# A change to a kernel

A Trainium2 kernel in Tile. Each change is traced through the code before it is run; then its result is given, and at the end why.

## The inputs

From the reference program:

~~~python
D_MODEL = 1024
BATCH = 1
SEQ = 256
DEPTH = 2
MIX_WIDTH = D_MODEL
GM_HEADS = 4
GM_WIDTH = MIX_WIDTH // 2
GM_HEAD_DIM = GM_WIDTH // GM_HEADS
GM_CHUNK = 128
GLA_HEADS = 4
GLA_WIDTH = MIX_WIDTH - GM_WIDTH
GLA_DV = GLA_WIDTH // GLA_HEADS
GLA_KEY_WIDTH = GLA_WIDTH // 2
GLA_DK = GLA_KEY_WIDTH // GLA_HEADS
GLA_GATE_RANK = 16
GLA_TAU = 16.0
GLA_CHUNK = 64
IN_COLS = 2 * GM_WIDTH + 2 * GLA_KEY_WIDTH + 2 * GLA_WIDTH + GLA_GATE_RANK
D_FF = 2816
N_EXPERTS = 8
TOP_K = 2
D_FF_EXPERT = 3584
N_DENSE = (DEPTH + 1) // 2
N_MOE = DEPTH // 2
LN_EPS = 1e-5
RMS_EPS = 1e-6
DEEPNORM_ALPHA = (2 * DEPTH) ** 0.25
DEEPNORM_BETA = (8 * DEPTH) ** -0.25
kernel_name = 'hybrid_gmlp_gla_deepnorm_moe'
_drawn_inputs = setup_inputs
def setup_inputs(seed: int = 0) -> dict:
    key = jax.random.key(seed)
    ks = jax.random.split(key, 22)
    nrm = jax.random.normal
    f32 = jnp.float32
    D = D_MODEL
    return {
        'x': nrm(ks[0], (BATCH, SEQ, D), f32),
        'w_in': nrm(ks[1], (DEPTH, D, IN_COLS), f32) * D ** -0.5,
        'gm_ws': nrm(ks[2], (DEPTH, GM_HEADS, GM_CHUNK, GM_CHUNK), f32) * GM_CHUNK ** -0.5,
        'gm_bs': 1.0 + 0.1 * nrm(ks[3], (DEPTH, GM_HEADS, GM_CHUNK), f32),
        'gm_ln_g': 1.0 + 0.1 * nrm(ks[4], (DEPTH, GM_WIDTH), f32),
        'gm_ln_b': 0.02 * nrm(ks[5], (DEPTH, GM_WIDTH), f32),
        'gla_wa2': nrm(ks[6], (DEPTH, GLA_GATE_RANK, GLA_KEY_WIDTH), f32) * GLA_GATE_RANK ** -0.5,
        'gla_ba': 0.1 * nrm(ks[7], (DEPTH, GLA_KEY_WIDTH), f32),
        'gla_norm_g': 1.0 + 0.1 * nrm(ks[8], (DEPTH, GLA_WIDTH), f32),
        'w_out': nrm(ks[9], (DEPTH, MIX_WIDTH, D), f32) * MIX_WIDTH ** -0.5 * DEEPNORM_BETA,
        'ln_mix_g': 1.0 + 0.1 * nrm(ks[10], (DEPTH, D), f32),
        'ln_mix_b': 0.02 * nrm(ks[11], (DEPTH, D), f32),
        'ffn_w_gate': nrm(ks[12], (N_DENSE, D, D_FF), f32) * D ** -0.5,
        'ffn_w_up': nrm(ks[13], (N_DENSE, D, D_FF), f32) * D ** -0.5,
        'ffn_w_down': nrm(ks[14], (N_DENSE, D_FF, D), f32) * D_FF ** -0.5 * DEEPNORM_BETA,
        'router_w': nrm(ks[15], (N_MOE, D, N_EXPERTS), f32) * D ** -0.5,
        'exp_w_gate': nrm(ks[16], (N_MOE, N_EXPERTS, D, D_FF_EXPERT), f32) * D ** -0.5,
        'exp_w_up': nrm(ks[17], (N_MOE, N_EXPERTS, D, D_FF_EXPERT), f32) * D ** -0.5,
        'exp_w_down': nrm(ks[18], (N_MOE, N_EXPERTS, D_FF_EXPERT, D), f32) * D_FF_EXPERT ** -0.5 * DEEPNORM_BETA,
        'ln_ffn_g': 1.0 + 0.1 * nrm(ks[19], (DEPTH, D), f32),
        'ln_ffn_b': 0.02 * nrm(ks[20], (DEPTH, D), f32),
    }
def setup_inputs(seed=0):
    import zlib
    import numpy as np
    out = dict(_drawn_inputs(seed))
    spreads = {}
    factors = {'gm_ln_b': 8.0, 'gla_ba': 5.099}
    for name, (base, spread) in spreads.items():
        noise = np.random.default_rng([zlib.crc32(name.encode()), seed]).standard_normal(out[name].shape)
        drawn = base * np.exp(spread * noise) if base else spread * noise
        out[name] = __import__('jax').numpy.asarray(drawn.astype(out[name].dtype))
    for name, factor in factors.items():
        out[name] = (out[name] * factor).astype(out[name].dtype)
    return out
~~~

## The kernel

This version passes the check below. Parts that the changes do not touch are left out, as marked.

~~~python
from contextlib import ExitStack
import concourse.bass as bass
import concourse.tile as tile
from concourse import mybir
from concourse.masks import make_identity
from concourse._compat import with_exitstack
F32 = mybir.dt.float32
F32R = mybir.dt.float32r
I32 = mybir.dt.int32
ET = mybir.EngineType
AF = mybir.ActivationFunctionType
ALU = mybir.AluOpType
AX = mybir.AxisListType
P = 128
D = 1024
KT = D // P
DEPTH = 2
H = 4
FF = 2816
FE = 3584
NE = 8
ALPHA = float((2 * DEPTH) ** 0.25)
LN_EPS = 1e-5
RMS_EPS = 1e-6
TAU = 16.0
NS = 16
NX = 4
NR = 6
NQ = 3
NC = 5
HALF = 64
LEAD_E = 12
@with_exitstack
def trunk(ctx: ExitStack, tc: tile.TileContext, x, w_in, gm_ws, gm_bs, gm_ln_g, gm_ln_b, gla_wa2, gla_ba,
          gla_norm_g, w_out, ln_mix_g, ln_mix_b, ffn_g, ffn_u, ffn_d, router_w, exp_g, exp_u, exp_d,
          ln_ffn_g, ln_ffn_b, out):
    nc = tc.nc
    x = x[0]
    out = out[0]
    const = ctx.enter_context(tc.tile_pool(name="const", bufs=1))
    wt = ctx.enter_context(tc.tile_pool(name="wt", bufs=1))
    act = ctx.enter_context(tc.tile_pool(name="act", bufs=2))
    mix_only = ctx.enter_context(ExitStack())
    mix = mix_only.enter_context(tc.tile_pool(name="mix", bufs=1))
    ps_y = ctx.enter_context(tc.tile_pool(name="psy", bufs=4, space=bass.MemoryType.PSUM))
    ps_w = ctx.enter_context(tc.tile_pool(name="psw", bufs=4, space=bass.MemoryType.PSUM))
    def f4(name, dt=F32, shape=(P, D)):
        return act.tile(list(shape), dt, tag="f4", name=name, bufs=2)
    def s2(name, dt=F32, shape=(P, 512)):
        return act.tile(list(shape), dt, tag="s2", name=name, bufs=6)
    def s1(name, dt=F32, shape=(P, 256)):
        return mix.tile(list(shape), dt, tag="s1", name=name, bufs=7)
    def m2(name, shape=(P, 512)):
        return mix.tile(list(shape), F32, tag="m2", name=name, bufs=5)
    def tiny(name, n, dt=F32):
        return act.tile([P, n], dt, tag="tiny", name=name, bufs=7, padded_shape=[P, 32])
    def psy(name, shape=(P, 512), dt=F32):
        return ps_y.tile(list(shape), dt, tag="y", name=name)
    def psw(name, shape=(P, 512), dt=F32):
        return ps_w.tile(list(shape), dt, tag="w", name=name)
# ... lines 61 to 63 left out
    warm = const.tile([P, 1], F32, name="warm")
    nc.vector.memset(warm, 0.0)
    nc.scalar.activation(warm, warm, AF.Gelu)
    ident = const.tile([P, P], F32, name="ident")
# ... lines 68 to 78 left out
    cmask = mix.tile([P, 2], F32, name="cmask")
# ... lines 80 to 82 left out
    tri_r = mix.tile([P, P], F32R, name="tri_r")
    nc.vector.tensor_copy(tri_r, tri)
    suf_r = mix.tile([P, P], F32R, name="suf_r")
    nc.vector.tensor_copy(suf_r, suf)
    cind_r = mix.tile([P, 2], F32R, name="cind_r")
    nc.vector.tensor_scalar(cind_r, cmask, 1.0 / TAU, None, op0=ALU.mult)
    mask_i = tri_r.bitcast(I32)
    mhalf = const.tile([P, 4], F32, name="mhalf")
# ... lines 91 to 93 left out
    for tb in range(2):
        t = mix.tile([P, 2, 2, P], F32, name=f"qbd{tb}")
        nc.gpsimd.memset(t, 0.0)
        qbd.append(t)
        t = mix.tile([P, H, P], F32, name=f"scT{tb}")
# ... lines 99 to 102 left out
    class Stream:
        def __init__(self):
            self.plan, self.index, self.parts, self.raw, self.held = [], {}, {}, {}, {}
            self.loaded = self.split = self.freed = 0
            self.whole = set()
            self.hold = False
            self.cap = 1000
            self.now = self.at = 0
            self.lead, self.reserve = 12, NR
        def add(self, key, src, a, b, pieces=1, ticks=4, whole=False):
            self.index[key] = len(self.plan)
            if whole:
                self.whole.add(self.index[key])
            self.plan.append((src, a, b, pieces, self.at))
            self.at += ticks
        def cols(self, key, w, c0, n, pieces=(1, 1), ticks=None, whole=()):
            v = w[:, c0:c0 + n].rearrange("(k p) n -> p k n", p=P)
            kk = 2048 // n
            for u in range(KT // kk):
                self.add((*key, u), v[:, u * kk:u * kk + kk, :], kk, n, pieces[u] if kk > 2 else 1, ticks or kk,
                         u in whole)
        def rows(self, key, w, r0, ticks=4, pieces=1, order="(k p) n -> p k n"):
            self.add(key, w[r0:r0 + 256, :].rearrange(order, p=P), 2, D, pieces, ticks)
        def slot(self, name, dt, a, b):
            n = idle.pop(0)
            t = room[n].tile([P, 2048], dt, tag=f"w{n}", name=name)
            return t[:, 0:a * b].rearrange("p (a b) -> p a b", a=a), n
        def load(self):
            i = self.loaded
            src, a, b, pieces, _ = self.plan[i]
            self.raw[i] = r, _ = self.slot(f"r{i}", F32, a, b)
            n = a // pieces
            for q in range(0, a, n):
                nc.sync.dma_start(r[:, q:q + n, :], src[:, q:q + n, :])
            self.loaded += 1
        def convert(self):
            for _ in self.converting():
                pass
# ... lines 141 to 161 left out
        def pump(self, most=100, lead=None):
            lead = lead or self.lead
            while True:
                while self.loaded < len(self.plan) and (
                        len(idle) > 1 + max(0, self.freed + self.reserve - self.split)):
                    self.load()
                if not most or self.split >= min(self.cap, len(self.plan)) or len(idle) < 2:
                    break
                if self.plan[self.split][4] > self.now + lead:
                    break
                self.convert()
                most -= 1
        def get(self, key):
            i = self.index[key]
            while self.split <= i:
                self.convert()
            return self.parts[i]
        def drop(self, key):
            i = self.index[key]
            if i not in self.whole:
                sh, sl = self.held[i]
                self.held[i] = sh,
                idle.append(sl)
        def free(self, key):
            assert self.index[key] == self.freed, (key, self.index[key], self.freed)
            self.parts.pop(self.freed)
            idle.extend(self.held.pop(self.freed))
            self.freed += 1
    W = Stream()
    class Task:
        def __init__(self, gen):
            self.gen, self.wait, self.over = gen, 0, False
            side.append(self)
            self.step()
        def step(self):
            try:
                self.wait = next(self.gen)
            except StopIteration:
                self.over = True
        def finish(self):
            while not self.over:
                self.step()
    side = []
    def tick(n=1):
        for _ in range(n):
            for t in list(side):
                if not t.over:
                    t.wait -= 1
                    if t.wait <= 0:
                        t.step()
            side[:] = [t for t in side if not t.over]
            W.now += 1
            W.pump(0 if W.hold else 100)
    def mm3(ps, xh, xl, wh, wl, start, stop):
        nc.tensor.matmul(ps, xh, wh, start=start, stop=False)
        nc.tensor.matmul(ps, xh, wl, start=False, stop=False)
        nc.tensor.matmul(ps, xl, wh, start=False, stop=stop)
    def split(dst_h, dst_l, src):
        nc.scalar.activation(dst_h, src, AF.Copy)
        nc.vector.tensor_tensor(dst_l, src, dst_h.bitcast(F32), op=ALU.subtract)
    def bcast(v, n):
        return v.rearrange("(o n) -> o n", o=1).broadcast_to([P, n])
    def load_gb(g, b, nm):
        r = []
        for v, n in ((g, "g"), (b, "b")):
            r.append([])
            for hf in range(2):
                t = s2(f"{n}{nm}{hf}")
                nc.gpsimd.dma_start(t, bcast(v[hf * 512:hf * 512 + 512], 512))
                r[-1].append(t)
        return r
    def rsqrt(dst, src, eps, n):
        nc.vector.tensor_scalar(dst, src, eps, None, op0=ALU.add)
        nc.gpsimd.tensor_tensor(dst, dst, mhalf[:, 0:n], op=ALU.pow)
    def norm(y, st, gt, bt, nm):
        mv = tiny(f"mv{nm}", 2)
        nc.vector.bn_aggr(mv, st)
        rs = tiny(f"rs{nm}", 1)
        rsqrt(rs, mv[:, 1:2], LN_EPS, 1)
        for hf in range(2):
            s = slice(hf * 512, hf * 512 + 512)
            nc.vector.scalar_tensor_tensor(y[:, s], y[:, s], mv[:, 0:1], gt[hf], op0=ALU.subtract, op1=ALU.mult)
            nc.vector.scalar_tensor_tensor(y[:, s], y[:, s], rs, bt[hf], op0=ALU.mult, op1=ALU.add)
    def x_parts(nm):
        return [act.tile([P, KT, P], F32R, tag=f"x{i}", name=f"x{i}{nm}", bufs=1) for i in "hl"]
    def slot_parts(nm):
        t = wt.tile([P, 2048], F32R, tag=f"w{NS + NX}", name=f"x{nm}").rearrange("p (i k n) -> p i k n", i=2, k=KT)
        return t[:, 0], t[:, 1]
    def to_T(tb, nm, xT):
        xh, xl = x_parts(f"{nm}{tb}") if tb == 0 else slot_parts(f"{nm}{tb}")
        xT[tb] = xh, xl
        for hf in range(2):
            tp = psw(f"tp{nm}{tb}{hf}", (P, 4, P))
            for j in range(4):
                c = (hf * 4 + j) * P
                nc.tensor.transpose(tp[:, j, :], xf[tb][:, c:c + P], ident)
            split(xh[:, hf * 4:hf * 4 + 4, :], xl[:, hf * 4:hf * 4 + 4, :], tp)
            if hf == 0:
                yield 1
    def ln_T(py, tb, gb, nm, xT, lag, release):
        W.hold = True
        st = tiny(f"st{nm}{tb}", 12)
# ... lines 264 to 275 left out
    def boundary(mm, py, gb, nm, xT, lead, release=True):
        W.lead = 100
        mm(0)
        W.lead = lead
        t0 = Task(ln_T(py, 0, gb, nm, xT, 9, False))
        mm(1)
        t0.finish()
        return Task(ln_T(py, 1, gb, nm, xT, 10, release))
    def products(keys, xT, n, nm, done, ready=None, paired=False):
        if paired:
            for i, key in enumerate(keys):
                ps = [psw(f"{nm}{i}{tb}") for tb in range(2)]
                for u in range(2):
                    wh, wl = W.get((*key, u))
                    for tb in range(2):
                        xh, xl = xT[tb]
                        for j in range(4):
                            k = 4 * u + j
                            mm3(ps[tb], xh[:, k, :], xl[:, k, :], wh[:, j, :], wl[:, j, :], k == 0, k == KT - 1)
                            tick()
                        if u == 1:
                            done(i, tb, ps[tb])
                    W.free((*key, u))
            return
        for tb in range(2):
            if tb == 1 and ready is not None:
                ready.finish()
            for i, key in enumerate(keys):
                p = psw(f"{nm}{i}{tb}")
                kk = 2048 // n
                for u in range(KT // kk):
                    wh, wl = W.get((*key, u))
                    xh, xl = xT[tb]
                    for j in range(kk):
                        k = u * kk + j
                        mm3(p[:, 0:n], xh[:, k, :], xl[:, k, :], wh[:, j, :], wl[:, j, :], k == 0, k == KT - 1)
                        tick()
                    if tb == 1:
                        W.free((*key, u))
                done(i, tb, p)
    def transposed_parts(sg, nm, kt):
        tp = psw(f"th{nm}", (P, 4, P))
        for j in range(kt):
            nc.tensor.transpose(tp[:, j, :], sg[:, j * P:(j + 1) * P], ident)
        ch = mix.tile([P, 4, P], F32R, tag="ch", name=f"ch{nm}", bufs=4)
        cl = mix.tile([P, 4, P], F32R, tag="cl", name=f"cl{nm}", bufs=4)
        split(ch[:, 0:kt, :], cl[:, 0:kt, :], tp[:, 0:kt, :])
        return ch, cl
    def row_mm(py, key, ck, cl, first, last):
        wh, wl = W.get(key)
        for j in range(2):
            for hf in range(2):
                s = slice(hf * 512, hf * 512 + 512)
                mm3(py[hf], ck[:, j, :], cl[:, j, :], wh[:, j, s], wl[:, j, s], first and j == 0, last and j == 1)
            tick(2)
    was, wa2 = [], []
    def thin(ps, w2, xT_tb, n):
        xh, xl = xT_tb
        for k in range(KT):
            nc.tensor.matmul(ps, w2[:, k, :], xh[:, k, :], start=k == 0, stop=False)
            nc.tensor.matmul(ps[0:n, :], w2[:, k, 0:n], xl[:, k, :], start=False, stop=k == KT - 1)
    stage = mix.tile([P, P], F32, name="stage")
    nc.gpsimd.memset(stage, 0.0)
    cols = const.tile([P, H * DEPTH], F32, name="cols")
    def column_vectors():
        stp = psy("stp", (P, P))
        nc.tensor.transpose(stp, stage, ident)
        nc.vector.tensor_copy(cols, stp[:, 0:H * DEPTH])
    def bs_col(l, h):
        return cols[:, H * l + h:H * l + h + 1]
    def small_weights(l, queue, lag):
        t = s2(f"wa{l}", F32, (P, KT, 16))
        queue.dma_start(t, w_in[l, :, 2560:2576].rearrange("(k p) n -> p k n", p=P))
        t2 = mix.tile([33, 256], F32, tag="wa2", name=f"wa2_{l}")
        for i in range(2):
            queue.dma_start(t2[i * 16:i * 16 + 16, :], gla_wa2[l])
        queue.dma_start(t2[32:33, :], gla_ba[l:l + 1, :])
        w2 = mix.tile([P, KT, 32], F32R, tag="wa", name=f"wa{l}")
        yield lag
        split(w2[:, :, 0:16], w2[:, :, 16:32], t)
        was.append(w2)
        wa2.append(t2)
    rw = const.tile([P, KT, 2 * NE], F32R, name="rw")
    def router_weights():
        t = s2("rws", F32, (P, KT, NE))
        nc.gpsimd.dma_start(t, router_w[0].rearrange("(k p) n -> p k n", p=P))
        yield 40
        split(rw[:, :, 0:NE], rw[:, :, NE:2 * NE], t)
# ... lines 364 to 380 left out
    def mixer_small(l, queue):
        gmg = m2(f"gmg{l}")
        gmb = m2(f"gmb{l}")
        wsn = m2(f"wsn{l}", (P, H, P))
        ngb = m2(f"ngb{l}")
        queue.dma_start(gmg, bcast(gm_ln_g[l], 512))
        queue.dma_start(gmb, bcast(gm_ln_b[l], 512))
        queue.dma_start(wsn, gm_ws[l].rearrange("h t s -> t h s"))
        queue.dma_start(ngb, bcast(gla_norm_g[l], 512))
        nc.gpsimd.affine_select(wsn, wsn, pattern=[[0, H], [-1, P]], compare_op=ALU.is_ge, fill=0.0, base=0,
                                channel_multiplier=1)
        return gmg, gmb, wsn, ngb
    def mixer(l, xT, small, ready, nxT):
# ... lines 394 to 397 left out
        tasks = {}
        def gated(i, tb, p):
            if i == 0:
                tasks["gv", tb] = Task(gated_v(tb, p))
            else:
                tasks["gu", tb] = Task(gated_u(tb, p))
# ... lines 404 to 437 left out
        def gated_u(tb, p):
            gu = s2(f"gu{l}{tb}")
            nc.scalar.activation(gu, p, AF.Gelu)
            yield 1
            tasks["gv", tb].finish()
            for h in range(H):
                s = slice(h * P, (h + 1) * P)
                nc.vector.scalar_tensor_tensor(gu[:, s], pms[tb][:, h, :], bs_col(l, h), gu[:, s],
                                               op0=ALU.add, op1=ALU.mult)
            yield 8
            cat[tb][0] = transposed_parts(gu, f"a{l}{tb}", 4)
# ... lines 449 to 451 left out
        def attend(i, tb, p):
            if i == 0:
                pqk[tb] = p
            else:
                vs[tb] = s2(f"v{l}{tb}")
                nc.scalar.activation(vs[tb], p, AF.Copy)
        def attention():
# ... lines 459 to 528 left out
            S = [None] * 4
# ... lines 530 to 576 left out
        def out_gate(i, tb, p):
            tasks["og", tb] = Task(gate_o(tb, p))
        def gate_o(tb, p):
            sg = s2(f"sg{l}{tb}")
            nc.scalar.activation(sg, p, AF.Silu)
            tasks["att"].finish()
            nc.vector.tensor_tensor(sg, ons[tb].rearrange("p a b -> p (a b)"), sg, op=ALU.mult)
            yield 5
            cat[tb][1] = transposed_parts(sg, f"b{l}{tb}", 4)
# ... lines 586 to 592 left out
        py = [[psy(f"wo{l}{tb}{hf}") for hf in range(2)] for tb in range(2)]
        def out_mm(u, tb):
            tasks["gu", tb].finish()
            if u >= 2:
                tasks["og", tb].finish()
            ch, cl = cat[tb][u // 2]
            s = slice(2 * (u % 2), 2 * (u % 2) + 2)
            row_mm(py[tb], ("wo", l, u), ch[:, s, :], cl[:, s, :], u == 0, u == 3)
            if tb == 1:
                W.free(("wo", l, u))
# ... lines 603 to 606 left out
    def silu(p, nm, n=512):
        sg = s2(f"sg{nm}")
        nc.scalar.activation(sg[:, 0:n], p[:, 0:n], AF.Silu)
        return sg
    def times(sg, p, n=512):
        nc.vector.tensor_tensor(sg[:, 0:n], p[:, 0:n], sg[:, 0:n], op=ALU.mult)
    GROUPS = [(c, min(512, FF - c)) for c in range(0, FF, 512)]
    def ffn_plan():
        for g, (c0, n) in enumerate(GROUPS):
            W.cols(("fg", g), ffn_g[0], c0, n)
            W.cols(("fu", g), ffn_u[0], c0, n)
            W.at += 16
            if 0 < g < len(GROUPS) - 1:
                for u in range(2):
                    W.rows(("fd", 2 * g - 2 + u), ffn_d[0], ((g - 1) * 2 + u) * 256, 8)
        for u in range(FF // 256 - 3, FF // 256):
            W.rows(("fd", u), ffn_d[0], u * 256)
        W.at += 12
    def ffn(xT, ready, nxT, between):
        nu = FF // 256
        py = [[psy(f"fy{tb}{hf}") for hf in range(2)] for tb in range(2)]
        hT = {}
        def down(u, tb):
            if (u // 2, tb, 0) in hT:
                hT[u // 2, tb, 0].finish()
            ch, cl = hT[u // 2, tb]
            s = slice(2 * (u % 2), 2 * (u % 2) + 2)
            row_mm(py[tb], ("fd", u), ch[:, s, :], cl[:, s, :], u == 0, u == nu - 1)
            if tb == 1:
                W.free(("fd", u))
        for g, (c0, n) in enumerate(GROUPS):
            pgs = {}
            def finish(tb, pu, g=g, n=n):
                sg = silu(pgs[tb], f"f{g}{tb}", n)
                times(sg, pu, n)
                yield 4
                hT[g, tb] = transposed_parts(sg, f"f{g}{tb}", n // P)
            def done(i, tb, p):
                if i == 0:
                    pgs[tb] = p
                else:
                    hT[g, tb, 0] = Task(finish(tb, p))
# ... lines 649 to 658 left out
    def groups(e):
        n = [512, 1024, 1024, 1024]
        if e == NE - 1:
            n.reverse()
        return [(sum(n[:g]), n[g]) for g in range(len(n))]
    NG = len(groups(0))
    def gate_units(e, g):
        return [("eg", e, g, u) for u in range(groups(e)[g][1] // 256)]
    def up_units(e, g):
        return [("eu", e, g, u) for u in range(groups(e)[g][1] // 256)]
    def down_units(e, g):
        return [("ed", e, g, u) for u in range(groups(e)[g][1] // 256)]
    PAIRS = "(p k) n -> p k n"
    def moe_plan():
        prev = None
        for e in range(NE):
            for g, (c0, n) in enumerate(groups(e)):
                W.cols(("eg", e, g), exp_g[0, e], c0, n, ticks=4, whole=(0,) if e + g else ())
                W.cols(("eu", e, g), exp_u[0, e], c0, n, ticks=4)
                if e + g == 0:
                    W.at += 16
                if prev:
                    down_plan(*prev)
                prev = e, g
        down_plan(*prev, pieces=2)
    def down_plan(e, g, pieces=1):
        for key in down_units(e, g):
            W.rows(key, exp_d[0, e], groups(e)[g][0] + key[-1] * 256, pieces=pieces, order=PAIRS)
    def moe_constants():
        iota = const.tile([P, P], F32, name="iota")
        nc.gpsimd.iota(iota, pattern=[[1, P]], base=0, channel_multiplier=0, allow_small_or_imprecise_dtypes=True)
        pri = const.tile([P, NE], F32, name="pri")
        nc.gpsimd.iota(pri, pattern=[[-1, NE]], base=NE, channel_multiplier=0, allow_small_or_imprecise_dtypes=True)
        one = const.tile([P, 1], F32, name="one")
        nc.gpsimd.memset(one, 1.0)
        ecst = const.tile([P, 2], F32, name="ecst")
        nc.gpsimd.memset(ecst, 2.718281828459045)
        pair = const.tile([2 * NE, NE], F32, name="pair")
        nc.vector.tensor_tensor(pair, ident[0:2 * NE, 0:NE], ident[0:2 * NE, NE:2 * NE], op=ALU.add)
        powers = const.tile([P, NE], F32, name="powers")
        for e in range(NE):
            nc.gpsimd.memset(powers[:, e:e + 1], float(2 ** e))
        fold = const.tile([P, HALF], F32, name="fold")
        nc.vector.tensor_tensor(fold, ident[:, 0:HALF], ident[:, HALF:P], op=ALU.add)
        return iota, pri, one.to_broadcast([P, P]), ecst, pair, fold, powers
    def moe(xT, ready, consts):
        iota, pri, ones, ecst, pair, fold, powers = consts
        mix_only.close()
        more = ctx.enter_context(tc.tile_pool(name="more", bufs=1))
        room.extend([more] * NX + [wt])
        idle.extend(range(NS, NS + NX))
        lg = const.tile([P, 2, NE], F32, name="lg")
        plt = psy("plt", (P, 2, NE))
        lTs = []
        def logits(tb):
            pl = psy(f"lg{tb}", (2 * NE, P))
            thin(pl, rw, xT[tb], NE)
            lT = s2(f"lT{tb}", F32, (2 * NE, P))
            nc.scalar.activation(lT, pl, AF.Copy)
            lTs.append(lT)
        def bc(t):
            return t.to_broadcast([P, 2, NE])
        pri_b = pri.unsqueeze(1).to_broadcast([P, 2, NE])
        def first_max(src, nm):
            m = const.tile([P, 2, 1], F32, name=f"m{nm}")
            nc.vector.tensor_reduce(m, src, axis=AX.X, op=ALU.max)
            q = const.tile([P, 2, NE], F32, name=f"q{nm}")
            nc.vector.tensor_tensor(q, src, bc(m), op=ALU.is_equal)
            nc.vector.tensor_tensor(q, q, pri_b, op=ALU.mult)
            r = const.tile([P, 2, 1], F32, name=f"r{nm}")
            nc.vector.tensor_reduce(r, q, axis=AX.X, op=ALU.max)
            nc.vector.tensor_tensor(q, q, bc(r), op=ALU.is_equal)
            return m, q
        total = const.tile([P, 2, 2], F32, name="total")
        sel = const.tile([P, 2, NE], F32, name="sel")
        rk = const.tile([P, 2, NE], F32, name="rk")
        gates = const.tile([P, 2, NE], F32, name="gates")
        cnt_i = const.tile([P, 1], I32, name="cnt_i")
        mask_i = const.tile([P, 1], I32, name="mask_i")
        small = const.tile([P, NE], F32, name="small")
        acc = [more.tile([P, D], F32, name=f"acc{tb}") for tb in range(2)]
        def hidden_parts(nm):
            return [more.tile([P, 4, P], F32R, tag=t, name=f"{t}{nm}", bufs=2) for t in ("ch", "cl")]
        def routing():
# ... lines 743 to 752 left out
            lg2 = const.tile([P, 2, NE], F32, name="lg2")
# ... lines 754 to 772 left out
            bits = const.tile([P, NE], F32, name="bits")
            msum = const.tile([P, 1], F32, name="msum")
# ... lines 775 to 785 left out
            cnt = const.tile([P, 1], F32, name="cnt")
# ... lines 787 to 790 left out
            w12 = const.tile([P, 2, 2], F32, name="w12")
            dl = const.tile([P, 2], F32, name="dl")
# ... lines 793 to 802 left out
        def block_columns(t, j):
            return t[:, j * P:(j + 1) * P]
        def hidden_columns(t, j):
            return t.rearrange("p (u c j) -> p u j c", u=2, j=2)[:, j // 2, j % 2, :]
        ybanks, tbanks = [], []
        def pst(name, shape):
            if not tbanks:
                return psw(name, shape)
            tbanks.append(tbanks.pop(0))
            t = tbanks[-1]
            if len(shape) == 2:
                return t[:, 0:shape[1]]
            return t[:, 0:shape[1] * shape[2]].rearrange("p (a b) -> p a b", a=shape[1])
        class Expert:
            def __init__(self, nm, rank, gate, fewer=None):
                self.nm, self.rank, self.gate, self.fewer = nm, rank, gate, fewer
                self.wide = None
                self.hT = {}
            def cases(self, few, many):
                if self.wide is None:
                    many()
                    return
                with tc.If(self.wide > 0) as c:
                    many()
                with c.Else():
                    few()
            def one_hot(self):
                nm = self.nm
                if self.fewer is not None:
                    slot = s2(f"slot{nm}")[:, 0:P]
                self.oh = s2(f"oh{nm}", F32, (P, 2, P))
                self.twice = self.oh
                for tb in range(2):
                    nc.vector.tensor_scalar(self.oh[:, tb, :], iota, self.rank(tb), None, op0=ALU.is_equal)
                if self.fewer is not None:
                    self.twice = s2(f"oh2{nm}", F32, (P, 2, P))
                    nc.vector.tensor_scalar(slot, iota, HALF - 0.5, self.fewer, op0=ALU.is_ge, op1=ALU.mult)
                    nc.vector.tensor_tensor(slot, slot, iota, op=ALU.add)
                    for tb in range(2):
                        nc.vector.tensor_scalar(self.twice[:, tb, :], slot, self.rank(tb), None, op0=ALU.is_equal)
            def parts(self, h, l, src):
                def few():
                    nc.scalar.activation(h[:, :, 0:HALF], src[:, :, 0:HALF], AF.Copy)
                    nc.vector.tensor_tensor(h[:, :, HALF:P], src[:, :, 0:HALF], h[:, :, 0:HALF].bitcast(F32),
                                            op=ALU.subtract)
                self.cases(few, lambda: split(h, l, src))
            def pick(self, p, src, columns=block_columns):
                for j in range(4):
                    for tb in range(2):
                        nc.tensor.matmul(p[:, j, :], columns(src[tb], j), self.oh[:, tb, :], start=tb == 0,
                                         stop=tb == 1)
            def gather_from_scratch(self):
                self.one_hot()
                yield 4
                yield from self.gather()
            def gather(self):
                nm = self.nm
                tp = pst(f"oht{nm}", (P, 2, P))
                for tb in range(2):
                    nc.tensor.transpose(tp[:, tb, :], self.twice[:, tb, :], ident)
                self.pt = act.tile([P, 2, P], F32R, tag="pt", name=f"pt{nm}")
                nc.scalar.activation(self.pt, tp, AF.Copy)
                self.x = xh, xl = x_parts(f"e{nm}")
                for hf in range(2):
                    p = pst(f"gx{nm}{hf}", (P, 4, P))
                    self.pick(p, [xf[tb][:, hf * 512:hf * 512 + 512] for tb in range(2)])
                    self.parts(xh[:, hf * 4:hf * 4 + 4, :], xl[:, hf * 4:hf * 4 + 4, :], p)
                    if hf == 0:
                        if self.wide is not None:
                            self.xw = more.tile([P, 4, P], F32, tag="xw", name=f"xw{nm}", bufs=1)
                            nc.scalar.activation(self.xw, p, AF.Copy)
                        yield 2
            def last_passes(self, rest, last):
                def run(ms):
                    for ps, x, w, stop in ms:
                        nc.tensor.matmul(ps, x, w, start=False, stop=stop, skip_group_check=True)
                self.cases(lambda: run(last), lambda: run([*rest, *last]))
            def product(self, units, n, nm):
                xh, xl = self.x
                nb = n // 512
                p = [psw(f"{nm}{b}") for b in range(nb)]
                kk = 2048 // n
                held, rest, last = [], [], []
                for u, ((wh, wl), free, drop) in enumerate(units):
                    if wl is not None:
                        held.append(free)
                    for j in range(kk):
                        k = kk * u + j
                        for b in range(nb):
                            s = slice(b * 512, b * 512 + 512)
                            tick()
                            if wl is None:
                                nc.tensor.matmul(p[b], self.xw[:, k, :], wh[:, j, s], start=k == 0, stop=False,
                                                 skip_group_check=True)
                                continue
                            nc.tensor.matmul(p[b], xh[:, k, :], wh[:, j, s], start=k == 0, stop=False,
                                             skip_group_check=True)
                            rest.append((p[b], xl[:, k, :], wh[:, j, s], False))
                            second = p[b], xh[:, k, :], wl[:, j, s], k == KT - 1
                            if k == KT - 1 or (u % 2, j, b) == (1, kk - 1, nb - 1):
                                last.append(second)
                            else:
                                nc.tensor.matmul(*second[0:3], start=False, stop=False, skip_group_check=True)
                    if wl is None:
                        free()
                    elif u % 2 == 0:
                        drop()
                    if u % 2 and (nb > 1 or u == 1):
                        self.last_passes(rest, last)
                        for free in held:
                            free()
                        held, rest, last = [], [], []
                return p
            def gated(self, pg, nm):
                t = [s2(f"sg{nm}{b}") for b in range(len(pg))]
                def all(f):
                    for o, i in zip(t, pg):
                        nc.scalar.activation(o, i, f)
                self.cases(lambda: all(AF.Copy), lambda: all(AF.Silu))
                return t
            def finish(self, g, sg, pu, lag=13):
                nm = f"e{self.nm}{g}"
                up = [s2(f"up{nm}{b}") for b in range(len(pu))]
                def copies():
                    for o, i in zip(up, pu):
                        nc.scalar.activation(o, i, AF.Copy)
                def products():
                    for o, i in zip(sg, pu):
                        times(o, i)
                self.cases(copies, products)
                self.hT[g] = []
                for b in range(len(pu)):
                    yield 4 if b else lag
                    self.hT[g].append(self.transposed(f"{nm}{b}", sg[b], up[b]))
                W.cap = len(W.plan)
            def transposed(self, nm, sg, up):
                tp = pst(f"th{nm}", (P, 4, P))
                ch, cl = hidden_parts(nm)
                hid = sg[:, 0:4 * HALF].rearrange("p (a b) -> p a b", a=4)
                def few():
                    for i, t in enumerate((sg, up)):
                        for j in range(4):
                            nc.tensor.matmul(tp[:, j, i * HALF:i * HALF + HALF], hidden_columns(t, j), fold,
                                             start=True, stop=True)
                    nc.scalar.activation(hid, tp[:, :, 0:HALF], AF.Silu)
                    nc.vector.tensor_tensor(hid, tp[:, :, HALF:P], hid, op=ALU.mult)
                    nc.vector.tensor_copy(ch[:, :, 0:HALF], hid)
                    nc.vector.tensor_tensor(ch[:, :, HALF:P], hid, ch[:, :, 0:HALF].bitcast(F32), op=ALU.subtract)
                def many():
                    for j in range(4):
                        nc.tensor.transpose(tp[:, j, :], hidden_columns(sg, j), ident)
                    split(ch, cl, tp)
                self.cases(few, many)
                return ch, cl
            def down(self, g, units, first, final):
                if first:
                    self.y = ybanks
                held, rest, last = [], ([], []), []
                for u, ((wh, wl), free, drop) in enumerate(units):
                    held.append(free)
                    ch, cl = self.hT[g][u // 2]
                    ending = final and u == 2 * len(self.hT[g]) - 1
                    for n in range(4):
                        j, hf = (n % 2, n // 2) if ending else (n // 2, n % 2)
                        k = 2 * (u % 2) + j
                        y = self.y[hf]
                        s = slice(hf * 512, hf * 512 + 512)
                        tick()
                        nc.tensor.matmul(y, ch[:, k, :], wh[:, j, s], start=first and u + j == 0, stop=False,
                                         skip_group_check=True)
                        rest[hf].append((y, cl[:, k, :], wh[:, j, s], False))
                        if (u % 2, n) == (1, 3) or ending and n == 1:
                            last = [(y, ch[:, k, :], wl[:, j, s], ending)]
                            self.last_passes(rest[hf] if ending else rest[0] + rest[1], last)
                        else:
                            nc.tensor.matmul(y, ch[:, k, :], wl[:, j, s], start=False, stop=False,
                                             skip_group_check=True)
                    if u % 2 == 0:
                        drop()
                    else:
                        for free in held:
                            free()
                        held, rest = [], ([], [])
            def scatter(self):
# ... lines 987 to 993 left out
                for hf in range(2):
# ... lines 995 to 1003 left out
                    yield 2
        def stream(keys):
            for key in keys:
                yield W.get(key), lambda key=key: W.free(key), lambda key=key: W.drop(key)
# ... lines 1008 to 1012 left out
        def first_done(i, tb, p):
            if i == 0:
                pgs[tb] = p
                return
            first[tb] = silu(pgs[tb], f"e0_{tb}")
            times(first[tb], p)
# ... lines 1019 to 1024 left out
        W.lead, W.reserve = LEAD_E, NC
        for i, t in enumerate((ybanks, ybanks, tbanks, tbanks)):
            t.append(psy(f"bank{i}"))
        def first_hidden():
            yield 4
            p = pst("gh", (P, 4, P))
            experts[0].pick(p, first, hidden_columns)
            ch, cl = hidden_parts("e0f")
            experts[0].parts(ch, cl, p)
            experts[0].hT[0] = [(ch, cl)]
        def down(e, g):
            experts[e].down(g, stream(down_units(e, g)), g == 0, g == NG - 1)
        prev = 0, 0
        hidden_tasks = {}
        for e, ex in enumerate(experts):
            for g, (c0, n) in enumerate(groups(e)):
                if (e, g) == (0, 0):
                    continue
                if g == 0:
                    tasks["gather", e].finish()
                if (e, g) == (NE // 2, 1):
                    most = nc.values_load(cnt_i[0:1, 0:1], min_val=0, max_val=2 * P)
                sg = ex.gated(ex.product(stream(gate_units(e, g)), n, f"eg{e}{g}"), f"e{e}{g}")
                if (e, g) == (0, 1):
                    hidden_tasks[0, 0] = Task(first_hidden())
                last = (e, g) == (NE - 1, NG - 1)
                if last:
                    W.cap = W.index[up_units(e, g)[-1]] + 2
                pu = ex.product(stream(up_units(e, g)), n, f"eu{e}{g}")
                task = Task(ex.finish(g, sg, pu, 9 if last else 13))
                if g == NG - 1 and e + 1 < NE:
                    tasks["gather", e + 1] = Task(experts[e + 1].gather())
                W.cap = len(W.plan) - 2 if last else len(W.plan)
                if prev in hidden_tasks:
                    hidden_tasks[prev].finish()
                down(*prev)
                if prev[1] == NG - 1:
                    Task(experts[prev[0]].scatter())
                prev = e, g
                hidden_tasks[e, g] = task
                if g == NG - 2 and e + 1 < NE:
                    experts[e + 1].one_hot()
        gb, y, sq = [W.slot(nm, F32, 2, D)[0] for nm in ("gb", "y", "sq")]
        for i, v in enumerate((ln_ffn_g[1], ln_ffn_b[1])):
            nc.sync.dma_start(gb[:, i, :], bcast(v, D))
        hidden_tasks[prev].finish()
        down(*prev)
        Task(experts[prev[0]].scatter()).finish()
        with tc.If(most > P):
            num = const.tile([P, 1], F32, name="num")
            nc.vector.memset(num, 0.0)
            eid = const.tile([P, NE], F32, name="eid")
            nc.vector.tensor_scalar(eid, pri, -1.0, float(NE), op0=ALU.mult, op1=ALU.add)
            with tc.For_i(0, NE) as ei:
                mine = tiny("mine", NE)
                nc.vector.tensor_scalar(mine, eid, num, None, op0=ALU.is_equal)
                rg = tiny("rg", 4)
                for i, t in enumerate((rk, gates)):
                    for tb in range(2):
                        pick = tiny(f"pick{i}{tb}", NE)
# ... lines 1085 to 1088 left out
                def w(t):
                    return t[0, bass.ds(ei, 1)].rearrange("o a b -> (o a) b")
                def units(plan):
                    own = Stream()
                    plan(own)
                    for key in list(own.index):
                        yield own.get(key), lambda key=key: own.free(key), lambda key=key: own.drop(key)
                def cols_of(t, g):
                    return units(lambda o: o.cols((), w(t), g * 512, 512))
                def rows_of(g):
                    return units(lambda o: [o.rows((u,), w(exp_d), (g * 2 + u) * 256, order=PAIRS) for u in range(2)])
                ex = Expert("z", lambda tb: rg[:, tb:tb + 1], lambda tb: rg[:, 2 + tb:3 + tb])
                Task(ex.gather_from_scratch()).finish()
                for g in range(FE // 512):
                    sg = ex.gated(ex.product(cols_of(exp_g, g), 512, f"egz{g}"), f"ez{g}")
                    pu = ex.product(cols_of(exp_u, g), 512, f"euz{g}")
                    Task(ex.finish(g, sg, pu)).finish()
                    ex.down(g, rows_of(g), g == 0, g == FE // 512 - 1)
                Task(ex.scatter()).finish()
            for tb in range(2):
                nc.vector.tensor_reduce(total[:, tb, :], acc[tb].rearrange("p (h n) -> p h n", h=2), axis=AX.X,
# ... lines 1110 to 1113 left out
        def centre(tb, hf):
            s = slice(hf * 512, hf * 512 + 512)
            nc.scalar.activation(sq[:, tb, s], acc[tb][:, s], AF.Square, bias=mean[:, tb:tb + 1],
                                 accum_out=ssq[:, tb, hf:hf + 1])
            nc.vector.scalar_tensor_tensor(y[:, tb, s], acc[tb][:, s], mean[:, tb:tb + 1], gb[:, 0, s],
                                           op0=ALU.add, op1=ALU.mult)
        def spread(tb):
            v = var[:, tb:tb + 1]
            nc.vector.tensor_tensor(v, ssq[:, tb, 0:1], ssq[:, tb, 1:2], op=ALU.add)
            nc.vector.tensor_scalar(v, v, 1.0 / D, LN_EPS, op0=ALU.mult, op1=ALU.add)
            nc.gpsimd.tensor_tensor(v, v, mhalf[:, 0:1], op=ALU.pow)
# ... lines 1125 to 1152 left out
    for _ in range(14):
# ... lines 1154 to 1157 left out
    for _ in to_T(0, "in", xT):
        pass
    for _ in u0:
        pass
    def rest_of_x():
        W.hold = True
        yield 2
        for _ in to_T(1, "in", xT):
            pass
        W.hold = False
        yield 4
        for _ in wa:
            pass
# ... lines 1171 to 1174 left out
    def small_of_1():
        small.append(mixer_small(1, nc.gpsimd))
# ... lines 1177 to 1183 left out
_INS = ['x', 'w_in', 'gm_ws', 'gm_bs', 'gm_ln_g', 'gm_ln_b', 'gla_wa2', 'gla_ba', 'gla_norm_g', 'w_out',
        'ln_mix_g', 'ln_mix_b', 'ffn_w_gate', 'ffn_w_up', 'ffn_w_down', 'router_w', 'exp_w_gate', 'exp_w_up',
        'exp_w_down', 'ln_ffn_g', 'ln_ffn_b']
def kernel(**inputs):
# ... lines 1188 to 1192 left out
    for name in _INS:
        a = np.ascontiguousarray(inputs[name])
        arrays[f"in_{name}"] = a
        args.append(nc.dram_tensor(f"in_{name}", a.shape, mybir.dt.from_np(a.dtype), kind="ExternalInput").ap())
    args.append(nc.dram_tensor("out_0", (1, 256, D), F32, kind="ExternalOutput").ap())
# ... lines 1198 to 1202 left out
~~~

## The check

Each version is built for the chip and then run in the instruction-level simulator with its race detector on. The run must end, and the outputs must be finite and agree with the reference within bounds. A version can fail by a data race, a semaphore race, a deadlock, NaN or inf, wrong values, a read of memory that it has not written, or a refusal by the build. The simulator fills memory that was never written with NaN and refuses most reads of bytes that still belong to an earlier tile. Tile gives a tile its slot at its first write; tiles of one tag take their slots in the order in which the code first writes them, while other ready work may be reordered; a deadlock over slots is found when the kernel is built.

## Change 1, to the kernel above

~~~diff
--- before.py
+++ after.py
@@ -24,7 +24,7 @@
 RMS_EPS = 1e-6
 TAU = 16.0
 NS = 16
-NX = 4
+NX = 3
 NR = 6
 NQ = 3
 NC = 5
@@ -698,7 +698,7 @@
         powers = const.tile([P, NE], F32, name="powers")
         for e in range(NE):
             nc.gpsimd.memset(powers[:, e:e + 1], float(2 ** e))
-        fold = const.tile([P, HALF], F32, name="fold")
+        fold = const.tile([P, HALF], F32R, name="fold")
         nc.vector.tensor_tensor(fold, ident[:, 0:HALF], ident[:, HALF:P], op=ALU.add)
         return iota, pri, one.to_broadcast([P, P]), ecst, pair, fold, powers
     def moe(xT, ready, consts):
@@ -840,12 +840,18 @@
                     nc.vector.tensor_tensor(slot, slot, iota, op=ALU.add)
                     for tb in range(2):
                         nc.vector.tensor_scalar(self.twice[:, tb, :], slot, self.rank(tb), None, op0=ALU.is_equal)
-            def parts(self, h, l, src):
+            def parts(self, h, l, src, first_few=None, first_many=None):
                 def few():
+                    if first_few:
+                        first_few()
                     nc.scalar.activation(h[:, :, 0:HALF], src[:, :, 0:HALF], AF.Copy)
                     nc.vector.tensor_tensor(h[:, :, HALF:P], src[:, :, 0:HALF], h[:, :, 0:HALF].bitcast(F32),
                                             op=ALU.subtract)
-                self.cases(few, lambda: split(h, l, src))
+                def many():
+                    if first_many:
+                        first_many()
+                    split(h, l, src)
+                self.cases(few, many)
             def pick(self, p, src, columns=block_columns):
                 for j in range(4):
                     for tb in range(2):
@@ -872,12 +878,17 @@
                             self.xw = more.tile([P, 4, P], F32, tag="xw", name=f"xw{nm}", bufs=1)
                             nc.scalar.activation(self.xw, p, AF.Copy)
                         yield 2
-            def last_passes(self, rest, last):
-                def run(ms):
+            def last_passes(self, rest, last, few=None):
+                def run(ms, then):
                     for ps, x, w, stop in ms:
                         nc.tensor.matmul(ps, x, w, start=False, stop=stop, skip_group_check=True)
-                self.cases(lambda: run(last), lambda: run([*rest, *last]))
-            def product(self, units, n, nm):
+                    if then:
+                        then()
+                self.cases(lambda: run(last, few), lambda: run([*rest, *last], None))
+            def folded(self, p, t):
+                nc.tensor.matmul(p[0:HALF], fold[HALF:P, :], t[HALF:P, :], start=False, stop=True,
+                                 skip_group_check=True)
+            def product(self, units, n, nm, few=None):
                 xh, xl = self.x
                 nb = n // 512
                 p = [psw(f"{nm}{b}") for b in range(nb)]
@@ -908,51 +919,60 @@
                     elif u % 2 == 0:
                         drop()
                     if u % 2 and (nb > 1 or u == 1):
-                        self.last_passes(rest, last)
+                        self.last_passes(rest, last, few if u == 1 else None)
                         for free in held:
                             free()
                         held, rest, last = [], [], []
                 return p
+            def second_parts(self, ps, nm):
+                t = [more.tile([P, 512], F32R, tag="second", name=f"{nm}{b}", bufs=2) for b in range(len(ps))]
+                def copies():
+                    for o, i in zip(t, ps):
+                        nc.scalar.activation(o[HALF:P], i[HALF:P], AF.Copy)
+                return t, copies
             def gated(self, pg, nm):
-                t = [s2(f"sg{nm}{b}") for b in range(len(pg))]
-                def all(f):
-                    for o, i in zip(t, pg):
-                        nc.scalar.activation(o, i, f)
-                self.cases(lambda: all(AF.Copy), lambda: all(AF.Silu))
-                return t
-            def finish(self, g, sg, pu, lag=13):
+                bg, copies = self.second_parts(pg, f"bg{nm}")
+                sg = [s2(f"sg{nm}{b}") for b in range(len(pg))]
+                def many():
+                    for o, i in zip(sg, pg):
+                        nc.scalar.activation(o, i, AF.Silu)
+                self.cases(copies, many)
+                def later():
+                    for i, t in zip(pg, bg):
+                        self.folded(i, t)
+                    for o, i in zip(sg, pg):
+                        nc.scalar.activation(o[0:HALF], i[0:HALF], AF.Silu)
+                return sg, later
+            def finish(self, g, sg, pu, lag=(6, 7)):
                 nm = f"e{self.nm}{g}"
-                up = [s2(f"up{nm}{b}") for b in range(len(pu))]
-                def copies():
-                    for o, i in zip(up, pu):
-                        nc.scalar.activation(o, i, AF.Copy)
+                bu, copies = self.second_parts(pu, f"bu{nm}")
                 def products():
                     for o, i in zip(sg, pu):
                         times(o, i)
                 self.cases(copies, products)
+                yield lag[0]
+                def few():
+                    for i, t in zip(pu, bu):
+                        self.folded(i, t)
+                    for o, i in zip(sg, pu):
+                        nc.vector.tensor_tensor(o[0:HALF], i[0:HALF], o[0:HALF], op=ALU.mult)
+                if self.wide is not None:
+                    self.cases(few, lambda: None)
                 self.hT[g] = []
                 for b in range(len(pu)):
-                    yield 4 if b else lag
-                    self.hT[g].append(self.transposed(f"{nm}{b}", sg[b], up[b]))
+                    yield 4 if b else lag[1]
+                    self.hT[g].append(self.transposed(f"{nm}{b}", sg[b]))
                 W.cap = len(W.plan)
-            def transposed(self, nm, sg, up):
+            def transposed(self, nm, sg):
                 tp = pst(f"th{nm}", (P, 4, P))
                 ch, cl = hidden_parts(nm)
-                hid = sg[:, 0:4 * HALF].rearrange("p (a b) -> p a b", a=4)
                 def few():
-                    for i, t in enumerate((sg, up)):
-                        for j in range(4):
-                            nc.tensor.matmul(tp[:, j, i * HALF:i * HALF + HALF], hidden_columns(t, j), fold,
-                                             start=True, stop=True)
-                    nc.scalar.activation(hid, tp[:, :, 0:HALF], AF.Silu)
-                    nc.vector.tensor_tensor(hid, tp[:, :, HALF:P], hid, op=ALU.mult)
-                    nc.vector.tensor_copy(ch[:, :, 0:HALF], hid)
-                    nc.vector.tensor_tensor(ch[:, :, HALF:P], hid, ch[:, :, 0:HALF].bitcast(F32), op=ALU.subtract)
+                    for j in range(4):
+                        nc.tensor.transpose(tp[:, j, 0:HALF], hidden_columns(sg[0:HALF], j), ident[0:HALF, 0:HALF])
                 def many():
                     for j in range(4):
                         nc.tensor.transpose(tp[:, j, :], hidden_columns(sg, j), ident)
-                    split(ch, cl, tp)
-                self.cases(few, many)
+                self.parts(ch, cl, tp, few, many)
                 return ch, cl
             def down(self, g, units, first, final):
                 if first:
@@ -1044,14 +1064,14 @@
                     tasks["gather", e].finish()
                 if (e, g) == (NE // 2, 1):
                     most = nc.values_load(cnt_i[0:1, 0:1], min_val=0, max_val=2 * P)
-                sg = ex.gated(ex.product(stream(gate_units(e, g)), n, f"eg{e}{g}"), f"e{e}{g}")
+                sg, later = ex.gated(ex.product(stream(gate_units(e, g)), n, f"eg{e}{g}"), f"e{e}{g}")
                 if (e, g) == (0, 1):
                     hidden_tasks[0, 0] = Task(first_hidden())
                 last = (e, g) == (NE - 1, NG - 1)
                 if last:
                     W.cap = W.index[up_units(e, g)[-1]] + 2
-                pu = ex.product(stream(up_units(e, g)), n, f"eu{e}{g}")
-                task = Task(ex.finish(g, sg, pu, 9 if last else 13))
+                pu = ex.product(stream(up_units(e, g)), n, f"eu{e}{g}", later)
+                task = Task(ex.finish(g, sg, pu, (3, 6) if last else (6, 7)))
                 if g == NG - 1 and e + 1 < NE:
                     tasks["gather", e + 1] = Task(experts[e + 1].gather())
                 W.cap = len(W.plan) - 2 if last else len(W.plan)
@@ -1100,7 +1120,7 @@
                 ex = Expert("z", lambda tb: rg[:, tb:tb + 1], lambda tb: rg[:, 2 + tb:3 + tb])
                 Task(ex.gather_from_scratch()).finish()
                 for g in range(FE // 512):
-                    sg = ex.gated(ex.product(cols_of(exp_g, g), 512, f"egz{g}"), f"ez{g}")
+                    sg, _ = ex.gated(ex.product(cols_of(exp_g, g), 512, f"egz{g}"), f"ez{g}")
                     pu = ex.product(cols_of(exp_u, g), 512, f"euz{g}")
                     Task(ex.finish(g, sg, pu)).finish()
                     ex.down(g, rows_of(g), g == 0, g == FE // 512 - 1)
~~~

### Trace

1. Hunks in order.
 - `NX = 3`: Stream slots in `more` are w16..w18; the extra `wt` slot is now tag `w19`.
 - `fold` becomes F32R, still [128, 64].
 - `parts`: optional callbacks run inside each branch, before the copies.
 - `last_passes`: `few` runs after `run(last)` in the Else branch.
 - `folded`: a new matmul into `p[0:64]` from partitions 64..127.
 - `product`: passes `few` only at `u == 1`.
 - `second_parts`: tag `second` in `more`, [128, 512] F32R, bufs=2.
 - `gated`, `finish`, `transposed`: `up` tiles go; folding moves into the PSUM banks of `pg` and `pu`.
 - Callers: a tuple is returned, lags are pairs, and the loop kernel drops `later`.

2. Slot numbering. `room.extend([more] * NX + [wt])` gives indices 16, 17, 18 in `more` and 19 in `wt`. `slot_parts` uses `w{NS + NX}` = `w19`, and `slot(19)` uses `tag=f"w{n}"` in the same pool. The names agree. Where 19 enters `idle` is left out.

3. Can 20 slots instead of 21 starve `idle.pop(0)`? `pump` itself calls `load` only while `len(idle) > 1 + max(0, freed + 5 - split)`. With no converted unit outstanding, 6 idle slots are needed before a load and 5 remain to be spent; with five outstanding, one remains after a load. A wide product holds at most two units before `free()`, the even one after `drop()`. The rule depends on outstanding units, not on the total, so one slot fewer mainly shortens the raw lookahead. At the tail, `W.slot` is taken three times, with at most two units left; 17 slots remain. `converting` is left out.

4. Space: `more` loses one 8192-byte slot and gains 2 x 2048 bytes, a net fall of 4096. `fold` keeps its size.

5. Does `folded` compute the right sum? The few case stores high parts in columns 0..63 of `xh` and low parts in 64..127. The product has rows 0..63 = xh·wh + xh·wl, and rows 64..127 = xl·wh + xl·wl. `fold[64+i, i]` = 1 from `ident[:, HALF:P]`, while `ident[:, 0:HALF]` is zero there. So `fold[64:128].T @ t[64:128]` gives row i the value of row 64+i. Shapes are [64, 64] and [64, 512] into [64, 512], one 2 KiB bank.

6. Raw units: `self.xw` is F32 and multiplies all 128 columns. With at most 64 tokens, `self.oh` compares ranks below 64 with `iota`, so columns 64..127 are zero. Raw units add nothing to rows 64..127, and folding does not count them twice.

7. Rounding: `o[HALF:P]` is written by ScalarE as F32R. Those rows are already the low-part correction, so rounding them loses a small fraction of a small term. `fold` holds 0 and 1. Both operands are F32R and each is written under that dtype.

8. Do the written bits let the addition happen? `pg` begins with `start=k == 0` on a 128-row output over 512 columns, so every quadrant has its bits set. The later matmul has `start=False`. The Trainium skill's PSUM page says `last_mm` has no effect, so an earlier `stop=True` does not end accumulation. The ScalarE copies leave the bits alone. The matmul adds.

9. Row tiles: `folded` uses rows 64..127 and writes a bank that full-array matmuls wrote. The PSUM page warns of collisions between row tiles in one bank. Here the copy into `t` must wait for those full-array matmuls, and `folded` reads `t`; that data chain separates them. Consecutive folds go to different banks (`pg[0]`, `pg[1]`). The four transposes of `transposed` all use rows 0..63, so they share a row tile. No overlap remains.

10. Run of `later` for (0,1), n = 1024: gate units u = 0..3 complete, then `gated` copies rows 64..127 in Else or writes Silu in If. The up product reaches u = 1: `last_passes(rest, last, few)` runs the up matmuls, both folds, then Silu of `o[0:64]`. At u = 3 `few` is None, so nothing folds twice. For n = 512, kk = 4 and only u = 1 exists; `later` still runs once. `down` uses the default None.

11. Does `finish` see `sg` written? The Task is built after the up product. Else copies `pu` rows 64..127 into `bu`; 6 ticks later it folds and multiplies `pu[0:64]` by `sg[0:64]`. Six ticks fit: even a two-unit `down` gives 8. If it were not reached there, `hidden_tasks[prev].finish()` forces it.

12. Tag `second` with two buffers: bg0, bg1 are last read at up u = 1; bu0, bu1 are first written after the up product, last read at 6 ticks. The next `gated` follows at least a `down` and a gate product. Writes and last reads alternate in code order, so no cycle forms.

13. PSUM tag `w`, four banks: pg and pu occupy four. The next gate product takes the pg banks, freed after up u = 1; the next up product takes the pu banks, freed after `few`. `pst` draws from `tbanks`, so transposes need no further `w` bank. At n = 1024 tag `s2` loses two tiles a group.

14. Unwritten bytes: in Else `sg[64:128]` is never written. Readers are `o[0:HALF]` and `hidden_columns(sg[0:HALF], j)`, [64, 128] against `ident[0:64, 0:64]`, output [128, 64] in `tp[:, j, 0:HALF]`. `parts` Else then reads only `src[:, :, 0:HALF]`. `times` on all rows is in If only, after Silu of all rows. `cl` is read only through `rest`, which Else omits.

15. Loop expert "z": `wide` is None, so `cases` calls the many path, `few` in `last_passes` stays unused, and `if self.wide is not None` skips the fold. The default `lag=(6, 7)` is indexed correctly. Its `second` tiles are never accessed.

16. `self.cases(few, lambda: None)` makes an If with an empty body before its Else. No nesting arises, since `later` and `few` call no `cases`. Whether the builder dislikes an empty branch is not shown; the Trainium skill does not say.

17. Engines: ScalarE and VectorE touch PSUM and SBUF with matching start partitions; `tensor_tensor` has one PSUM input. Each operand is legal by the printed rules.

18. No fault was found. The riskiest access is the late accumulation `folded(i, t)` into a closed `pg` bank; `start=False` with bits set by the 128-row first matmul makes it add, and it carries `skip_group_check=True`, like the matmuls of `product`. Residual risk lies in the empty If body and in the left-out Stream lines. The forecast is a pass.

Verdict before the run: it passes the check (chance of passing: 77 in 100).

### Result

The version passed the check.

## Why change 1 passed

A near version deadlocked:

~~~text
DeadlockException: Deadlock detected!
Tile sge010_3600 (needed by I-3602, BassTileConditionalBlock from kernel.py::825) is waiting for a slot of tag 's2' of pool 'act' (bufs=6); only 3 of that tag's slots are held (by oh0_3323, sge0_0_3297, sge0_1_3520), but this control-flow block can't start until as many are free as its body uses.
Tile r84_3642 (needed by I-3643, InstDMACopy from kernel.py::136) is waiting for a slot of tag 'w16' of pool 'more' (bufs=1); all of that tag's slots are held by r73_3167.
If the tiles on a line above must be live at the same time, raise bufs= for their tag or give some of them another tag.
  line 1218, in kernel: with tile.TileContext(nc) as tc:
~~~

From that version to this one:

~~~diff
--- before.py
+++ after.py
@@ -25,5 +25,5 @@
 TAU = 16.0
 NS = 16
-NX = 4
+NX = 3
 NR = 6
 NQ = 3
@@ -926,5 +926,5 @@
                 return p
             def second_parts(self, ps, nm):
-                t = [s2(f"{nm}{b}", F32R) for b in range(len(ps))]
+                t = [more.tile([P, 512], F32R, tag="second", name=f"{nm}{b}", bufs=2) for b in range(len(ps))]
                 def copies():
                     for o, i in zip(t, ps):
~~~

The tightest place is tag `s2` of pool `act` (bufs=6) at group (0, 1), where n is 1024. The loop calls `ex.gated` before `Task(first_hidden())`. Three tiles are still held there, as the message lists: `oh0`, `sge0_0` and `sge0_1`. The last two are the `first` tiles that `first_hidden` has yet to read.

The rule comes from the message: a control-flow block "can't start until as many are free as its body uses".

In the near version `second_parts` used `t = [s2(f"{nm}{b}", F32R) for b in range(len(ps))]`. The block of `self.cases(copies, many)` then wrote four `s2` tiles, two for `bg` and two for `sg`, with three free. The block waited for the `first` tiles, whose reader is coded after it. The second line, on `w16`, is likely a consequence: the stream stalls behind the blocked group.

Here `more.tile([P, 512], F32R, tag="second", name=f"{nm}{b}", bufs=2)` gives `bg` its own two slots. The block needs two `s2` slots and three are free. The kernel before change 1 also wrote only two `sg` tiles in that block. Tag `second` holds too: `later` reads `bg` at up unit u == 1, before the `bu` tiles are first written in `finish`.

On a chip. No chip run of this version is shown, and a pass in the simulator leaves that open.

The trace in hindsight. The forecast was right, but no step counted the slots that decide the case. Step 13 gives `s2` one clause, "loses two tiles a group", with no sum for the block at (0, 1): three held plus two needed, of six. Step 12 found the separate tag `second` free of a cycle, which is half the reason.

Step 3 is false in "6 idle slots are needed before a load and 5 remain": `len(idle) > 1 + 5` needs 7, and 6 remain. Step 10 is false in "only u = 1 exists": n = 512 gives the units 0 and 1, and `last_passes` is reached at u == 1 alone, so its conclusion that `later` runs once stands.

Steps 2 and 3 rested partly on left-out lines. Step 16 left the empty If body open, and the result settles that the build accepts it. It also settles the Stream doubt for this kernel in the check.

To carry over. When tiles written inside a `tc.If` block are added or move to another tag, add the slots that the block's body uses to those still held by tiles that the body does not use and whose last reader is coded after the block, and compare the sum with bufs.
